# A change to a kernel

A Trainium2 kernel in raw Bass. Each change is traced through the code before it is run; then its result is given, and at the end why.

## The inputs

From the reference program:

~~~python
D_MODEL = 1024
BATCH = 1
SEQ = 256
DEPTH = 2
HEAD_DIM = 64
A_WIDTH = D_MODEL // 2
A_HEADS = A_WIDTH // HEAD_DIM
DILATED_BRANCHES = ((128, 1), (512, 4), (2048, 16))
BLOCK = 128
B_WIDTH = D_MODEL // 2
B_GROUPS = 4
B_GROUP_CH = B_WIDTH // B_GROUPS
CHUNK = 128
C_WIDTH = D_MODEL // 2
CONV_WIDTH = 31
D_WIDTH = D_MODEL // 2
D_HEADS = D_WIDTH // HEAD_DIM
N_BUCKETS = 32
MAX_DISTANCE = 2048
N_GROUPS = 4
EXPERTS_PER_GROUP = 4
N_EXPERTS = N_GROUPS * EXPERTS_PER_GROUP
EXPERT_TOP_K = 2
D_EXPERT = D_MODEL // 2
EPS = 1e-6
NEG = -1e30
N_EVEN = (DEPTH + 1) // 2
N_ODD = DEPTH // 2
DEPTH_2 = 1
GRID_W = 64
D_A = D_MODEL
A_BLOCKS = 16
A_BW = D_A // A_BLOCKS
CONV_W = 4
RG_C = 8.0
N_HEADS = 16
D_B = N_HEADS * HEAD_DIM
WIN_R = 8
WIN_C = 16
IN_SPLITS = (D_A, D_A, D_B, D_B, D_B, D_B, D_MODEL, D_MODEL)
IN_COLS = sum(IN_SPLITS)
_drawn_inputs = setup_inputs
def setup_inputs(seed=0):
    out = dict(first_inputs(seed))
    for name, value in second_inputs(seed + 1).items():
        if name != "x":
            out[name + "_2"] = value
    return out
def setup_inputs(seed=0):
    import zlib
    import numpy as np
    out = dict(_drawn_inputs(seed))
    spreads = {}
    factors = {'ev_gmlp_ln_g': 3.842,
     'ev_gmlp_ln_b': 8.0,
     'ev_b_s': 2.827,
     'od_b_dw': 7.937,
     'od_conv_ln_g': 2.678,
     'od_conv_ln_b': 8.0,
     'moe_b_group': 8.0,
     'moe_b_router': 8.0,
     'g_pre_2': 3.391,
     'b_r_f_2': 50.764,
     'b_i_f_2': 29.635,
     'b_r_b_2': 59.419,
     'b_i_b_2': 29.833,
     'rpb_2': 8.0,
     'g_final_2': 8.53,
     'conv_b_2': 4.234}
    for name, (base, spread) in spreads.items():
        noise = np.random.default_rng([zlib.crc32(name.encode()), seed]).standard_normal(out[name].shape)
        drawn = base * np.exp(spread * noise) if base else spread * noise
        out[name] = __import__('jax').numpy.asarray(drawn.astype(out[name].dtype))
    for name, factor in factors.items():
        out[name] = (out[name] * factor).astype(out[name].dtype)
    return out
~~~

## The kernel

This version passes the check below. Parts that the changes do not touch are left out, as marked.

~~~python
from contextlib import ExitStack
import numpy as np
import concourse.bass as bass
from concourse import mybir
F32 = mybir.dt.float32
BF16 = mybir.dt.bfloat16
I32 = mybir.dt.int32
ALU = mybir.AluOpType
ACT = mybir.ActivationFunctionType
AX = mybir.AxisListType.X
P = 128
D = 1024
KT = D // P
S = 256
# ... lines 15 to 35 left out
K_ID, K_GE, K_LT, K_ONE, K_NEG, K_NAM, K_IOTA, K_W = 0, 128, 256, 384, 512, 640, 704, 832
# ... lines 37 to 92 left out
def program(nc, a, out):
    ctx = ExitStack()
    with ctx:
        named = {}
        def sem(name):
            if name not in named:
                named[name] = ctx.enter_context(nc.semaphore(name))
            return named[name]
# ... lines 101 to 125 left out
        ps = [ctx.enter_context(nc.psum_tensor(f"bank{n}", [P, 512], F32)) for n in range(8)]
# ... lines 127 to 194 left out
        ident = kc[:, K_ID:K_ID + P]
        ge = kc[:, K_GE:K_GE + P]
        lt = kc[:, K_LT:K_LT + P]
        ones = kc[:, K_ONE:K_ONE + P]
# ... lines 199 to 306 left out
        def _(sp):
# ... lines 308 to 351 left out
        def _(pe):
# ... lines 353 to 392 left out
                if t:
                    mm.then_inc(unit_done if b else bank_full[k0], 1)
            def quarter_by_token(name, lhs, q):
                b, part = divmod(q, 2)
                if q == 0:
                    held[name] = weights()
                k0 = bank_of(name, b)
                for k in range(4 * part, 4 * part + 4):
                    mm = pe.matmul(ps[k0][:, :], lhs[:, k, b * P:(b + 1) * P], held[name][:, k, :],
                                   start=(k == 0), stop=(k == KT - 1))
                if part:
                    mm.then_inc(unit_done if b else bank_full[k0], 1)
            def by_token(name, lhs, middle=lambda: None, order=range(KT), arrived=lambda b, k: None):
                w = weights()
                for b in range(TT):
                    if b:
                        middle()
                    k0 = bank_of(name, b)
                    for i, k in enumerate(order):
                        arrived(b, k)
                        mm = pe.matmul(ps[k0][:, :], lhs[:, k, b * P:(b + 1) * P], w[:, k, :],
                                       start=(i == 0), stop=(i == KT - 1))
                    mm.then_inc(unit_done if b else bank_full[k0], 1)
            def group_main(group, parts=range(4)):
                bank, side = group_bank(group), group // 6
                for r in parts:
                    if r == 0 and group in (0, 6):
                        pe.wait_ge(sem("setup_ready"), 4 if group else 1)
                    elif r == 0:
                        pe.wait_ge(sem("ada_ready"), 4 * group)
                    w = weights(2048)
                    for k in (2 * r, 2 * r + 1):
                        for g in range(4):
                            mm = pe.matmul(bank[32 * g:32 * g + 32, :], c_rep[:, side, k, :],
                                           w[:, k % 2, 512 * g:512 * g + 512], start=(k == 0), stop=(k == KT - 1),
                                           tile_position=(0, 32 * g))
                    mm.then_inc(unit_done, 1)
            def group_whole(group, last):
                pe.wait_ge(sem("ada_ready"), 4 * group)
                pe.wait_ge(sem("modulation_summed"), summed_at(unit_of[f"ada{last}"]))
                part = sum_of(last)
                for g in range(4):
                    mm = pe.matmul(group_bank(group)[32 * g:32 * g + 32, :], ones[:, 0:32],
# ... lines 436 to 441 stand in the diff
                for c in range(4):
                    mm = pe.matmul(ps[4][:, 4 * c:4 * c + 4], part[:, c * P:(c + 1) * P], one_of_32,
                                   start=True, stop=True)
                mm.then_inc(sem("ada_cols_full"), 1)
            def last_columns():
                pe.wait_ge(sem("ada_ready"), 28)
                for n in (28, 29):
                    pe.wait_ge(sem("modulation_summed"), summed_at(unit_of[f"ada{n}"]))
                    part = sum_of(n)
                    for c in range(4):
                        o = 4 * (n - 28) + c
                        mm = pe.matmul(ps[4][:, o:o + 1], part[:, c * P:(c + 1) * P], ones[:, 0:1],
                                       start=True, stop=True)
                mm.then_inc(sem("ada_cols_full"), 1)
            def gate_row(name, b):
                if b == 0:
                    pe.wait_ge(sem("diag_ready"), "BD".index(name[-1]) + 1)
                k0 = bank_of(name, b)
                pe.matmul(ps[k0][:, :], ones, gate_diag[:, b * 512:(b + 1) * 512], start=True, stop=True)\
                  .then_inc(bank_full[k0], 1)
            def turn_x():
                pe.wait_ge(sem("xn_ready_act"), 1)
                pe.wait_ge(sem("xn_ready_dve"), 1)
                for b in range(4):
                    for k in (2 * b, 2 * b + 1):
                        for t in range(TT):
                            o = (k % 2) * S + t * P
                            mm = pe.transpose(ps[b][:, o:o + P], xn[:, t, k * P:(k + 1) * P], ident)
                    mm.then_inc(sem("turned"), 1)
            def turn_half(r, t, part):
                for k in range(4 * part, 4 * part + 4):
                    mm = pe.transpose(turned_bank(r, t, part)[:, k % 4 * P:k % 4 * P + P],
                                      xn[:, t, k * P:(k + 1) * P], ident)
                return mm
            def turn_tile(r, t):
                no = r - 1
                pe.wait_ge(sem("xn_dve"), 2 * no + t + 1)
                if t == 1:
                    pe.wait_ge(sem("xn_act"), no + 1)
                for part in range(2):
                    turn_half(r, t, part).then_inc(sem("tile_turned"), 1)
            def state_there(r):
                def arrived(k):
                    if r == 0:
                        engine, n = ("dve" if k % 4 >= 2 else "act"), 2 * (k // 4) + (k % 2 if k else 1)
                    else:
                        engine, n = ("act", k) if k < 4 else ("dve", k - 4)
                    pe.wait_ge(sem(f"hT_{engine}"), 4 * r + n + 1)
                return arrived
            def turn_rows(which, blocks):
                rows_wait(pe, which)
                for n, rows in blocks:
                    mm = pe.transpose(ps[5][:, n * P:n * P + rows], stage[0:rows, n, :], ident[0:rows, 0:rows])
                mm.then_inc(sem("cv_full"), 1)
            pe.wait_ge(sem("kc_loaded"), 16)
            turn_rows("urgent", ((0, P),))
            group_main(0, (0,))
            pe.wait_ge(sem("onehot_loaded"), 32)
            pe.wait_ge(sem("constants_ready"), 1)
            pe.matmul(ps[7][0:8, 0:384], rel_ext[0:64, :], onehot[0:64, :], start=True, stop=True)\
              .then_inc(sem("setup_full"), 1)
# ... lines 503 to 508 stand in the diff
            mm.then_inc(sem("setup_full"), 1)
# ... lines 510 to 515 stand in the diff
                ks, qs = ([v[64 * half:64 * half + 64, p, :] for half in range(2)] for v in (kT, qT))
                for half in range(2):
                    pe.matmul(ps[6 + half][:, 0:S], qs[half][:, P:S], ks[half], start=True, stop=True)
                for half in range(2):
                    pe.matmul(ps[6 + half][:, S:S + P], qs[half][:, 0:P], ks[half][:, 0:P], start=True, stop=True)\
                      .then_inc(sem("scores_full"), 1)
            def stick_scores(p):
                pe.wait_ge(sem("o_taken"), 8 if p < 3 else 10)
                banks = [stick_bank(2 * p + half) for half in range(2)]
                ks, qs = ([v[64 * half:64 * half + 64, p, :] for half in range(2)] for v in (kT, qT))
                for half in range(2):
                    pe.matmul(banks[half][:, 0:S], ks[half][:, 0:P], qs[half], start=True, stop=True)
                for half in range(2):
                    pe.matmul(banks[half][:, S:S + P], ks[half][:, P:S], qs[half][:, P:S], start=False, stop=True,
                              skip_group_check=True).then_inc(sem("scores_full"), 1)
            def stick_sums(p):
                for h in (2 * p, 2 * p + 1):
                    pe.wait_ge(sem("probs_ready"), 8 + h + 1)
                    sp_h, bank = sp_sb[:, h % 4, :], stick_bank(h)
                    pe.matmul(bank[:, 0:S], neg_ge, sp_h[:, 0:S], start=False, stop=True, skip_group_check=True)
                    pe.matmul(bank[:, S:S + P], neg_ge, sp_h[:, S:S + P], start=False, stop=True,
                              skip_group_check=True)
                    pe.matmul(bank[:, P:S], neg_ones, sp_h[:, S:S + P], start=False, stop=True,
                              skip_group_check=True).then_inc(sem("probsT_full"), 1)
            def stick_values(p):
                pe.wait_ge(sem("probsT_ready"), 8 + 2 * p + 2)
                bank = stick_bank(2 * p)
                outs = [bank[64 * half:64 * half + 64, 0:S] for half in range(2)]
                vs = [v_tok[:, :, 64 * (2 * p + half):64 * (2 * p + half) + 64] for half in range(2)]
                for half in range(2):
                    pe.matmul(outs[half], vs[half][:, 0, :], att_sb[:, half, 0:S], start=True, stop=True)
                for half in range(2):
                    mm = pe.matmul(outs[half][:, P:S], vs[half][:, 1, :], att_sb[:, half, S:S + P], start=False, stop=True,
                                   skip_group_check=True)
                mm.then_inc(sem("o_full"), 2)
            def pair_scores(p):
                if p:
                    pe.wait_ge(sem("max_ready"), 8 + 2 * p)
                for t in range(TT):
                    for half in range(2):
                        q, k = (v[64 * half:64 * half + 64, p % 4, :] for v in (qT, kT))
                        mm = pe.matmul(ps[6 + half][:, t * S:(t + 1) * S], q[:, t * P:(t + 1) * P], k,
                                       start=True, stop=True)
                        if t:
                            mm.then_inc(sem("scores_full"), 1)
            def turn_near(h):
# ... lines 562 to 567 left out
                for m, blk in enumerate((p[:, 0:P], p[:, S:S + P], p[:, P:S], p[:, S + P:2 * S])):
                    mm = pe.transpose(ps[5][:, m * P:(m + 1) * P], blk, ident)
                mm.then_inc(sem("probsT_full"), 1)
            def pair_values(p):
# ... lines 572 to 575 left out
                        c = 64 * (2 * p % 8 + half)
                        mm = pe.matmul(ps[4][64 * half:64 * half + 64, 0:S], v_tok[:, t, c:c + 64],
                                       near_prT[half][:, t * S:(t + 1) * S], start=(t == 0), stop=(t == TT - 1),
                                       skip_group_check=True)
                mm.then_inc(sem("o_full"), 2)
            def turn(h):
                pe.wait_ge(sem("probs_ready"), h + 1)
                if h % 2:
                    pe.wait_ge(sem("probsT_ready"), h)
                elif h:
                    pe.wait_ge(sem("o_taken"), h)
                p = pr[:, h % 2, :]
                for m, blk in enumerate((p[:, S:S + P], p[:, 0:P], p[:, P:S])):
                    mm = pe.transpose(ps[5][:, m * P:(m + 1) * P], blk, ident)
                mm.then_inc(sem("probsT_full"), 1)
            def values(p):
                pe.wait_ge(sem("probsT_ready"), 2 * p + 2)
                outs = [ps[5][64 * half:64 * half + 64, 0:S] for half in range(2)]
                vs = [v_tok[:, :, 64 * (2 * p + half):64 * (2 * p + half) + 64] for half in range(2)]
                for half in range(2):
                    pe.matmul(outs[half], vs[half][:, 0, :], dilated_prT[half][:, 0:S], start=True, stop=True)
                for half in range(2):
                    mm = pe.matmul(outs[half][:, P:S], vs[half][:, 1, :], dilated_prT[half][:, S:S + P], start=False,
                                   stop=True, skip_group_check=True)
                mm.then_inc(sem("o_full"), 2)
            def experts(layer):
                first = moe_start[layer]
                gate = ("gateB", "gateD")[layer]
                pe.wait_ge(sem("rw_loaded"), 16 * 7 * (layer + 1))
                group = ROUTED_GROUPS[layer]
                pe.wait_ge(sem("ada_ready"), 4 * group)
                for r in range(2):
                    for g in range(4):
                        state_there(2 * layer + 1)(4 * r + g)
                        mm = pe.matmul(ps[4][32 * g:32 * g + 32, 0:S], rw[:, 4 * r + g, :], hT[:, 4 * r + g, :],
                                       start=(r == 0), stop=(r == 1), tile_position=(0, 32 * g))
                mm.then_inc(sem("routing_sums_full"), 1)
                gate_row(gate, 0)
                pe.wait_ge(sem("constants_ready"), 2 * layer + 2)
                pe.wait_ge(sem("routed"), 4 * layer + 1)
                for t in range(TT):
                    mm = pe.matmul(ps[4][:, S + 20 * t:S + 20 * t + 20], logit_parts[:, t * P:(t + 1) * P], sel,
                                   start=True, stop=True)
                mm.then_inc(sem("routing_sums_full"), 1)
# ... lines 620 to 625 stand in the diff
                pe.matmul(ps[4][:, 400:416], ones, mask[:, 0, :], start=True, stop=False)
                pe.matmul(ps[4][:, 400:416], lt, mask[:, 1, :], start=False, stop=True)
                pe.matmul(ps[4][:, 416:432], ones, mask[:, 0, :], start=True, stop=False)
                pe.matmul(ps[4][:, 416:432], ones, mask[:, 1, :], start=False, stop=True)\
                  .then_inc(sem("routing_sums_full"), 1)
                group_main(group, (3,))
                def left_over():
                    pe.wait_ge(sem("ada_part_taken"), copied_at(group))
                    pe.wait_ge(sem("routed"), 4 * layer + 4)
                    pe.matmul(ps[5][:, 480:512], ones, rt[:, 576:608], start=True, stop=True)\
                      .then_inc(sem("over_full"), 1)
                def clear_sums():
                    taken(pe, gate)
                    pe.wait_ge(sem("constants_ready"), 2 * layer + 3)
                    zero = hidT[:, 0:2, :].rearrange("p a b -> p (a b)").bitcast(BF16)
                    for b in range(4):
                        mm = pe.matmul(ps[b][:, :], zero[:, 0:P], zero, start=True, stop=True, skip_group_check=True)
                def landed(m, j):
                    n = first + m
                    pe.wait_ge(loaded[n % RING], (j + (n // RING + 1)) * 16)
                done = PAIRS * layer
                def gather(j):
                    pe.wait_ge(sem("pick_ready"), j + (done + 1))
                    for b in range(2):
                        for k in range(4 * b, 4 * b + 4):
                            for t in range(TT):
                                mm = pe.matmul(ps[6 + b][:, (k % 4) * P:(k % 4 + 1) * P],
                                               xn[:, t, k * P:(k + 1) * P], pick[:, t, :],
                                               start=(t == 0), stop=(t == TT - 1))
                        mm.then_inc(sem("gather_full"), 1)
                def by_split(what, which, emit, order, ahead=None, first_uneven=None):
                    name = {n: f"{what}_{n}_of_{layer}" for n in ("rare", 1, 3, 2, "done")}
                    def usual():
                        with nc.body(name[2], valid_engines=[pe.engine]):
                            emit(2)
                            leaves = pe.br(name["done"])
                            if ahead is not None:
                                leaves.branch_hint(ahead)
                    def uneven(n):
                        with nc.body(name[n], valid_engines=[pe.engine]):
                            if n == 1 and first_uneven is not None:
                                here = first_uneven
                            else:
                                here = pe.mark_branch_hint_location()
# ... lines 670 to 683 left out
                def chunks(bank, lhs, k, m0, cut, n, start, stop):
                    s0 = (first + m0) % RING
                    for g in range(CHUNKS):
                        col, e = CHUNK * g, int(g >= n)
                        mm = pe.matmul(bank[col:col + CHUNK, :], lhs[:, k, col:col + CHUNK], ring[:, (s0 + e) % RING, cut],
                                       start=start, stop=stop, tile_position=(0, col))
                    return mm
                def gate_up(j, n):
                    pe.wait_ge(sem("x_cur_act"), j + (done + 1))
                    for bank, m0 in ((4, 0), (5, 2)):
                        landed(m0, j)
                        landed(m0 + 1, j)
                        for k in range(KT):
                            if bank == 4 and k == 4:
                                pe.wait_ge(sem("x_cur_dve"), j + (done + 1))
                            mm = chunks(ps[bank], x_cur, k, m0, slice(k * 512, k * 512 + 512), n,
# ... lines 700 to 714 left out
                def turn_hid(j):
                    pe.wait_ge(sem("hid_ready"), j + (done + 1))
                    for f in range(4):
                        mm = pe.transpose(ps[4][:, f * P:(f + 1) * P], hid.rearrange("p (a f) -> p f a", f=4)[:, f, :],
                                          ident)
                    mm.then_inc(sem("hidT_full"), 1)
                def turn_weights(j):
                    pe.wait_ge(sem("pick_g_ready"), j + (done + 1))
                    for t in range(TT):
                        mm = pe.transpose(ps[5][:, t * P:(t + 1) * P], pick_g[:, t, :], ident)
                    mm.then_inc(sem("gT_full"), 1)
                    pe.wait_ge(sem("late_ready"), layer + 1)
                    pe.reg_load(split_reg, split[0:1, layer, bass.ds(j + 1, 1)])
                    landed(4, j)
                    landed(5, j)
                    with pe.If(j < PAIRS - 1):
                        pe.wait_ge(sem("x_cur_act"), j + (done + 2))
                        pe.wait_ge(sem("x_cur_dve"), j + (done + 2))
                def down(j, n):
                    pe.wait_ge(sem("hidT_ready"), j + (done + 1))
                    for half in range(2):
                        for f in range(4):
                            mm = chunks(ps[6 + half], hidT, f, 4,
                                        slice(f * D + half * 512, f * D + half * 512 + 512), n,
                                        f == 0, f == 3)
                        if half == 0:
                            mm.then_inc(sem("down_full"), 1)
                        else:
                            mm.then_inc(unit_done, 2)
                clear_sums()
                pe.wait_ge(sem("pick_ready"), done + 1)
                pe.reg_load(split_reg, split[0:1, layer, 0:1])
                gather(0)
                left_over()
                with pe.Fori(0, PAIRS) as j:
                    which = pe.snap(split_reg)
                    pe.reg_alu(uneven_reg, split_reg, 1, ALU.bitwise_and)
                    ahead = pe.mark_branch_hint_location(uneven_reg)
                    later = []
                    by_split("gate_up", which, lambda n: gate_up(j, n), "usual first", ahead)
                    with pe.If(j > 0):
                        results(j - 1)
                    with pe.If(j < PAIRS - 1):
                        gather(j + 1)
                    turn_hid(j)
                    with pe.If(j > 0):
                        scatter(j - 1)
                    turn_weights(j)
                    by_split("down", which, lambda n: down(j, n), "usual first")
                    pe.wait_ge(sem("g_cur_ready"), j + (done + 1))
                group_columns(group)
                results(PAIRS - 1)
                scatter(PAIRS - 1)
                unit[0] = first + 6 * PAIRS
# ... lines 769 to 774 stand in the diff
                with nc.body(f"late_pe{layer}", valid_engines=[pe.engine]):
                    left_over_tokens(layer)
                nc.switch_bb(f"on_pe{layer}")
            def left_over_tokens(layer):
                r = 2 * layer + 2
                pe.wait_ge(sem("x_half"), 4 * r)
                pe.wait_ge(sem("ada_ready"), 4 * ROUTED_GROUPS[layer] + 4)
                late_experts(layer)
                pe.wait_ge(sem(f"late_xn{layer}"), 1)
                for t in range(TT):
                    for part in range(2):
                        mm = turn_half(r, t, part)
                mm.then_inc(sem(f"late_turned{layer}"), 1)
                pe.br(f"on_pe{layer}")
            def late_experts(layer):
                with pe.Fori(0, LATE) as j:
                    there = pe.value_load(late[0:1, layer, 0, bass.ds(j, 1)], min_val=0, max_val=1)
                    with pe.If(there > 0):
                        for m, w in enumerate(o_w[:2]):
                            pe.wait_ge(sem(f"o_loaded{layer}{m}"), j * 16 + 16)
                            wv = w.rearrange("p (k c) -> p k c", c=512)
                            for c in range(4):
                                for k in range(KT):
                                    mm = pe.matmul(ps[2 * m + c // 2][:, (c % 2) * S:(c % 2) * S + S],
                                                   wv[:, k, c * P:(c + 1) * P], hT[:, k, :],
                                                   start=(k == 0), stop=(k == KT - 1))
                        mm.then_inc(sem(f"o_hid_full{layer}"), 1)
                        pe.wait_ge(sem(f"o_hid_ready{layer}"), j + 1)
                        pe.wait_ge(sem(f"o_loaded{layer}2"), j * 16 + 16)
                        wv = o_w[2].rearrange("p (f c) -> p f c", c=D)
                        for t in range(TT):
                            for half in range(2):
                                for f in range(4):
                                    mm = pe.matmul(ps[4 + 2 * t + half][:, :], o_hidT[:, f, t * P:(t + 1) * P],
                                                   wv[:, f, half * 512:(half + 1) * 512],
                                                   start=(f == 0), stop=(f == 3))
                        mm.then_inc(sem(f"o_y_full{layer}"), 1)
                        pe.wait_ge(sem(f"o_y_taken{layer}"), j + 1)
            by_channel("ev0", hT, arrived=state_there(0))
            pe.wait_ge(sem("cv_ready"), 2)
            turn_rows("taps", ((2, 124), (3, 32)))
            by_channel("ev1", hT)
            def first_dilated():
                for name in ("ev0", "ev1"):
# ... lines 819 to 870 left out
            def mixed_products(r, near_there, far_sem, far_count, group):
# ... lines 872 to 875 left out
                def product(bank, tokens, w, start, done):
                    for k in range(4):
                        mm = pe.matmul(ps[bank][:, :], tokens[:, k, :], w[:, k, :], start=(start and k == 0), stop=(k == 3),
# ... lines 879 to 909 left out
            def late_products():
                near, far = slice(4, 8), slice(0, 4)
                def product(bank, tokens, w, start, done, by=1):
                    for k in range(4):
                        mm = pe.matmul(bank[:, :], tokens[:, k, :], w[:, k, :], start=(start and k == 0), stop=(k == 3),
# ... lines 915 to 949 left out
            def first_scores():
# ... lines 951 to 956 left out
                for ct in range(4):
                    mm = pe.matmul(ps[4][:, S:2 * S], ones, cacc[:, ct, :], start=(ct == 0), stop=(ct == 3))
# ... lines 959 to 968 left out
            for ct in range(4):
                mm = pe.matmul(ps[2][:, S:2 * S], ones, csq[:, ct, :], start=(ct == 0), stop=(ct == 3))
# ... lines 971 to 1048 left out
            def output_products():
                first_cols, last_cols = weights(), weights()
                def product(bank, tokens, w, start=True):
                    for k in range(4):
                        mm = pe.matmul(bank[:, :], tokens[:, k, :], w[:, k, :], start=(start and k == 0), stop=(k == 3),
# ... lines 1054 to 1074 left out
        def _(act):
# ... lines 1076 to 1083 left out
            act.preload_act_table(ACT.Silu)
            def cond(n, c0):
                return act.activation(c_rep[:, n, :, :], bc(cv[:, c0:c0 + KT].unsqueeze(2), [P, KT, 32]), ACT.Silu)
            act.wait_ge(sem("cv_full"), 1)
            act.copy(cv[:, 0:P], ps[5][:, 0:P]).then_inc(sem("cv_ready"), 1)
            act.wait_ge(sem("cv_ready"), 1)
# ... lines 1090 to 1193 left out
            def softplus_log(h):
                b = h % 4
                act.wait_ge(sem("abs_ready"), h + 1)
                step(act.activation(e_sb[:, b, :], e_sb[:, b, :], ACT.Exp))
                step.wait()
                act.activation(e_sb[:, b, :], e_sb[:, b, :], ACT.Ln, bias=1.0).then_inc(sem("log_ready"), 1)
# ... lines 1200 to 1203 left out
            def stick_out(p):
                act.wait_ge(sem("o_full"), 8 + 2 * p + 2)
                act.copy(oT[:, 4 + p, :], stick_bank(2 * p)[:, 0:S]).then_inc(sem("o_taken"), 2)
# ... lines 1207 to 1213 left out
            def pair_out(p):
                act.wait_ge(sem("o_full"), 16 + 2 * p + 2)
                act.copy(oT[:, p, :], ps[4][:, 0:S]).then_inc(sem("o_taken"), 2)
            def dilated_out(p):
                act.wait_ge(sem("o_full"), 2 * p + 2)
                act.copy(oT[:, p, :], ps[5][:, 0:S]).then_inc(sem("o_taken"), 2)
            def early_diagonals(name):
# ... lines 1221 to 1223 left out
                for k in range(KT):
                    ins = act.activation(gate_diag[:, k * P:(k + 1) * P], ident, ACT.Copy,
# ... lines 1226 to 1230 left out
            def experts(layer):
# ... lines 1232 to 1249 left out
                def pair(j, last=False):
                    act.wait_ge(unit_done, j * 6 + done_at(first + 1))
                    act.activation(silu_g, ps[4][:, :], ACT.Silu).then_inc(sem("silu_ready"), 1)
# ... lines 1253 to 1265 left out
            def late_experts(layer):
                with act.Fori(0, LATE) as j:
                    there = act.value_load(late[0:1, layer, 0, bass.ds(j, 1)], min_val=0, max_val=1)
                    with act.If(there > 0):
                        act.wait_ge(sem(f"o_hid_full{layer}"), j + 1)
                        for b in range(2):
                            ins = act.activation(o_silu[:, 2 * b:2 * b + 2, :],
                                                 ps[b][:, :].rearrange("p (a b) -> p a b", b=S), ACT.Silu)
                        ins.then_inc(sem(f"o_silu_ready{layer}"), 1)
            def left_over_tokens(layer):
                act.preload_act_table(ACT.Silu)
                late_experts(layer)
                act.preload_act_table(ACT.Sqrt)
# ... lines 1279 to 1288 left out
            act.wait_ge(sem("cv_full"), 2)
            act.copy(cv[:, P:CV_DW], ps[5][:, P:CV_DW]).then_inc(sem("cv_ready"), 1)
# ... lines 1291 to 1293 left out
            act.wait_ge(sem("cv_ready"), 2)
# ... lines 1295 to 1298 left out
            act.wait_ge(sem("cv_full"), 3)
            act.copy(cv[:, CV_DW:CV_DW + 124], ps[5][:, 2 * P:2 * P + 124])
            act.copy(cv[:, CV_CW2:CV_END], ps[5][:, 3 * P:3 * P + 32]).then_inc(sem("cv_ready"), 1)
# ... lines 1302 to 1321 left out
                    group_copy(1)
                    root(small[:, MV + 4:MV + 6], "ms_ready", "root_ready", 2)
                if p == 2:
                    both("ev3", uT, ACT.Gelu_apprx_tanh)
            def routed_norm(r):
                no = r - 1
                act.preload_act_table(ACT.Sqrt)
                halves = ((0, 1), (0, 0), (1, 0)) if r == 1 else ((1, 0), (0, 0), (0, 1))
                for n, (t, h) in enumerate(halves):
                    act.wait_ge(sem("x_half"), 4 * no + n + 1)
                    square_half(t, h, mix_squares)
                    if (t, h) == (0, r // 2):
                        act.wait_ge(sem("x_sum"), 4 * no + n + 1)
                        tile_root(0, no, sq(0, h))
                act.wait_ge(sem("x_half"), 4 * no + 4)
                square_half(1, 1, mix_squares)
                act.wait_ge(sem("x_sum"), 4 * no + 4)
                tile_root(1, no, sq(1, 1))
                second_tile(r)
                for t in range(TT):
                    tile_out(r, t)
                act.preload_act_table(ACT.Exp)
            act.wait_ge(sem("gmlp_ready"), 2)
            early_diagonals("gateB")
            routed_norm(1)
            experts(0)
            act.preload_act_table(ACT.Sqrt)
            some = late_flag(0)
            state_norm(2)
            go_on(0, some)
            for t in range(TT):
                tile_out(2, t)
            both("od0", aT)
            both("od1", glT, ACT.Tanh, 0.5)
            act.preload_act_table_set("natural_log_exp_and_others")
            both("od2", qT, scale=0.125)
            group_copy(4)
            both("od3", kT)
            group_copy(5)
            for h in range(3):
                softplus_log(h)
            take("od4", 0, v_tok[:, 0, :])
            softplus_log(3)
            take("od4", 1, v_tok[:, 1, :])
# ... lines 1366 to 1385 stand in the diff
                                     bias=cv[:, CV_LNB + ct:CV_LNB + ct + 1], scale=cv[:, CV_LNG + ct:CV_LNG + ct + 1])
            ins.then_inc(sem("conv_ready"), 1)
            early_diagonals("gateD")
            routed_norm(3)
            act.dma_start(fn_bc, a["final_norm_g"].partition_broadcast(P)).then_inc(sem("last_gains_loaded"), 16)
            experts(1)
            act.preload_act_table(ACT.Sqrt)
            some = late_flag(1)
            state_norm(4)
            go_on(1, some)
            for t in range(TT):
                tile_out(4, t)
            root(small[:, RSTD:RSTD + 2], "ms_ready", "root_ready", 4)
            for i, name in enumerate(("in0", "in1")):
                for b in range(2):
                    c = 4 * i + 2 * b
                    take(name, b, xa_raw[:, c:c + 2, 2:2 + S])
            both("in4", qT, scale=0.125)
            both("in6", kT)
            tokens("in8", v_tok)
            def half_tanh(name, dst, signal=None):
                for b in range(2):
                    if signal is None:
                        take(name, b, dst[:, 2 * b:2 * b + 2, :], ACT.Tanh, 0.5)
                        continue
                    src, _ = full_at(act, name, b)
                    act.activation(dst[:, 2 * b:2 * b + 2, :], src[:, :].rearrange("p (a b) -> p a b", b=S),
                                   ACT.Tanh, scale=0.5).then_inc(sem(signal), 1)
            def recurrence(ct, way):
                n = 2 * ct + way
                act.wait_ge(sem("rg_gates_full"), 2 * ct + 2)
                if ct:
                    act.wait_ge(sem("rg_scanned"), n - 1)
                t, t_i = rg_t[way], rg_ti[way]
                hr, hi = 16 + 16 * way + ct, 24 + 16 * way + ct
                step(act.activation(t, ps[4][:, way * S:way * S + S], ACT.Tanh, scale=0.5, bias=rgc[:, hr:hr + 1]))
                act.activation(t_i, ps[5][:, way * S:way * S + S], ACT.Tanh, scale=0.5, bias=rgc[:, hi:hi + 1])\
                   .then_inc(sem("rg_gates_taken"), 1)
                step.wait()
                c = 8 * way + ct
                step(act.activation(rg_decay[way], t, ACT.Exp, scale=rgt[:, c:c + 1], bias=rgt[:, c:c + 1]))
                step(act.activation(t, t, ACT.Tanh, scale=rgc[:, c:c + 1], bias=rgc[:, c:c + 1]))
            def recurrence_roots():
                step.wait()
                for way in range(2):
                    act.activation(rg_root[way], rg_t[way], ACT.Sqrt).then_inc(sem("rg_root_ready"), 1)
            def evict(name):
# ... lines 1433 to 1446 left out
                if name == "in9":
                    act.wait_ge(sem("o_full"), 16 + 8)
# ... lines 1449 to 1485 left out
            act.preload_act_table(ACT.Sqrt)
# ... lines 1487 to 1502 left out
        def _(dve):
# ... lines 1504 to 1717 left out
            def score_max(kind, ahead=0):
# ... lines 1719 to 1723 left out
                bank, p = ps[6 + n % 2], pr[:, n % 2, :]
# ... lines 1725 to 1736 left out
                for m, (cut, n_row, bias) in enumerate(both):
                    step(ttr(by_row(p[:, cut], n_row), by_row(bank[:, cut], n_row), bias, ALU.add, ALU.max, -3e38,
# ... lines 1739 to 1788 left out
            def late_list(layer):
# ... lines 1790 to 1792 left out
                step(dve.tensor_tensor_scan(place, ones[:, 0:EXPERTS], has, 0.0, ALU.mult, ALU.add))
# ... lines 1794 to 2026 left out
            dve.wait_ge(sem("cv_ready"), 2)
# ... lines 2028 to 2134 left out
            def times_gate_row(tmp, bank, half, read, count):
                dve.tensor_tensor(tmp, bank[:, :], gate_bc[:, half * 512:half * 512 + 512], ALU.mult).then_inc(read, 1)
# ... lines 2137 to 2144 left out
            def routing_constants():
                step(dve.tensor_tensor(sel, ident[:, 0:20], ident[:, 32:52], ALU.add))
                for g in (2, 3):
                    step.wait()
                    ins = dve.tensor_tensor(sel, sel, ident[:, 32 * g:32 * g + 20], ALU.add)
# ... lines 2150 to 2192 left out
            def routed_norm(r, beside_products):
# ... lines 2194 to 2201 left out
                bank = ps[2 * (n % 2)]
                step(dve.tensor_tensor(t0, bank[:, :], gate_bc[:, 512:1024], ALU.mult))
                times_gate_row(t1, bank, 0, sem("product_added"), 2 + 1)
# ... lines 2205 to 2253 left out
            dve.wait_ge(sem("cv_ready"), 3)
# ... lines 2255 to 2452 left out
            def add_product(t, h, bank, done=False):
                dve.wait_ge(sem("product_added"), n_added[0])
                v = half_of(x, t, h)
                ins = dve.tensor_tensor(v, v, bank[:, :], ALU.add)
# ... lines 2457 to 2535 left out
        def _(pool):
            step = Steps(pool, "pool_steps")
            sent = Steps(pool, "pool_sent", 16)
            def load_router(layer):
                with nc.allow_non_contiguous_dma(reason="rows of four logits"):
                    srcs = [a["moe_w_group"][layer]] + [a["moe_w_router"][layer, g] for g in range(4)]
                    for n, src in enumerate(srcs):
                        pool.dma_start(rw[:, :, 4 * n:4 * n + 4], src.rearrange("(p k) g -> p k g", p=P))\
                           .then_inc(sem("rw_loaded"), 16)
                pool.dma_start(rb[:, 0:4], a["moe_b_group"][layer].partition_broadcast(P))\
                   .then_inc(sem("rw_loaded"), 16)
                pool.dma_start(rb[:, 4:20], a["moe_b_router"][layer].rearrange("g e -> (g e)").partition_broadcast(P))\
                   .then_inc(sem("rw_loaded"), 16)
# ... lines 2549 to 2562 left out
            load_router(0)
# ... lines 2564 to 2591 left out
                    which = late[0:1, layer, 1, bass.ds(j, 1)] if not isinstance(j, int) else late[0:1, layer, 1, 0:1]
                    expert = pool.value_load(which, min_val=0, max_val=EXPERTS - 1)
                    for m, w in enumerate((a["moe_w_gate"], a["moe_w_up"], a["moe_w_down"])):
                        order = "e (k p) c -> p (e k) c" if m == 2 else "e (p k) c -> p (e k) c"
                        src = w[layer][bass.ds(expert, 1)].rearrange(order, p=P)
                        pool.dma_start(o_w[m].rearrange("p (k c) -> p k c", c=src.shape[2]), src)\
                            .then_inc(sem(f"o_loaded{layer}{m}"), 16)
                there = pool.value_load(late[0:1, layer, 0, 0:1], min_val=0, max_val=1)
                with pool.If(there > 0):
                    load(0)
                with pool.Fori(1, LATE) as j:
                    there = pool.value_load(late[0:1, layer, 0, bass.ds(j, 1)], min_val=0, max_val=1)
                    with pool.If(there > 0):
                        pool.wait_ge(sem(f"o_y_taken{layer}"), j)
                        load(j)
            def load_bias(pair):
                with nc.allow_non_contiguous_dma(reason="one row per query"):
                    for half, h in ((0, 0), (0, 1), (1, 0), (1, 1)):
                        src = bass.AP(rpb_dram.tensor, (2 * pair + h) * 7 * P + (1 - half) * P + 1,
                                      [[1, GRID], [P, 6], [1, GRID]])
                        dst = bias_n[64 * half:64 * half + 64, pair % 2, h, :].rearrange("p (i c) -> p i c", c=GRID)
                        pool.dma_start(dst, src).then_inc(sem(f"bias_n_loaded{pair % 2}"), 16)
            def load_gates(ct):
                for s_, name in enumerate(("w_r_f_2", "w_i_f_2", "w_r_b_2", "w_i_b_2")):
                    for half in range(2):
                        p0 = 64 * (half if s_ % 2 == 0 else 1 - half)
                        pool.dma_start(rg_w[p0:p0 + 64, ct % 2, s_, :], a[name][0, 2 * ct + half])\
                            .then_inc(sem(f"rg_w_loaded{ct % 2}"), 16)
            def turn_channels(ct):
                for p0 in (0, 64):
                    pool.dma_start(xc_turned[p0:p0 + 64, ct % 2, :], xc[64 - p0:P - p0, ct, :])\
                        .then_inc(sem(f"xc_turned_loaded{ct % 2}"), 16)
            pool.wait_ge(sem("ada_ready"), 8)
            broadcast_gate(0, mod[:, 16:24])
            affine_by_row(0)
            pool.wait_ge(sem("ada_ready"), 12)
            step(pool.memset(rpb_pad[0:16, :, :], 0.0))
            step.wait()
            with nc.allow_non_contiguous_dma(reason="short rows"):
                sent(pool.dma_start(rpb_pad[0:16, :, 48:79], a["rpb_2"][0, :, 4:11, :]))
            sent.wait()
            turned_row = bass.AP(rpb_pad.tensor, rpb_pad.offset + P - 1, [[rpb_pad.ap[0][0], 16], [P, 7], [-1, P]])
            step(pool.tensor_copy(rpb_back[0:16, :, :], turned_row))
            step.wait()
# ... lines 2636 to 2643 stand in the diff
                load_bias(n)
                load_gates(n)
            affine_by_row(1)
            overflow(1)
            pool.wait_ge(sem("xc_ready"), 1)
            for n in range(2):
                turn_channels(n)
            pool.wait_ge(sem("half_gate_ready"), 1)
            broadcast_gate(2, half_gate[:, :])
            for h in range(12):
                if h % 2 == 0:
                    pool.wait_ge(sem("max_ready"), 8 + h + 2)
                    load_bias(h // 2 + 2)
                if h < KT - 2:
                    pool.wait_ge(sem("rg_gates_full"), 2 * h + 2)
                    load_gates(h + 2)
                    turn_channels(h + 2)
_INS = ["x", "c", "rel_bias", "norm1_g", "norm2_g", "w_ada", "b_ada", "ev_w_in", "ev_w_out", "ev_gmlp_ln_g",
        "ev_gmlp_ln_b", "ev_w_s", "ev_b_s", "od_w_in", "od_w_out", "od_w_dw", "od_b_dw", "od_conv_ln_g",
        "od_conv_ln_b", "moe_w_group", "moe_b_group", "moe_w_router", "moe_b_router", "moe_w_gate", "moe_w_up",
        "moe_w_down", "final_norm_g", "c_2", "g_pre_2", "w_c_2", "b_c_2", "w_in_2", "conv_w_2", "conv_b_2",
        "w_r_f_2", "b_r_f_2", "w_i_f_2", "b_i_f_2", "lam_f_2", "w_r_b_2", "b_r_b_2", "w_i_b_2", "b_i_b_2",
        "lam_b_2", "rpb_2", "w_pa_2", "w_pb_2", "w_o_2", "g_final_2"]
def kernel(**inputs):
    import concourse.bacc as bacc
    from concourse.bass_utils import run_bass_kernel_spmd
    nc = bacc.Bacc("TRN2", target_bir_lowering=False, num_devices=1)
    main, early, onehot = tables()
    arrays = {name: np.ascontiguousarray(inputs[name]) for name in _INS}
    arrays |= {"k_main": main, "k_early": early, "k_onehot": onehot}
    sent, aps = {}, {}
    for name, v in arrays.items():
        sent[f"in_{name}"] = v
        aps[name] = nc.dram_tensor(f"in_{name}", v.shape, mybir.dt.from_np(v.dtype), kind="ExternalInput").ap()
    out = nc.dram_tensor("out_0", (1, S, D), F32, kind="ExternalOutput").ap()
    program(nc, aps, out)
    r = run_bass_kernel_spmd(nc, [sent], core_ids=[0])
    return r.results[0]["out_0"]
~~~

## The check

Each version is built for the chip and then run in the instruction-level simulator with its race detector on. The run must end, and the outputs must be finite and agree with the reference within bounds. A version can fail by a data race, a semaphore race, a deadlock, NaN or inf, wrong values, a read of memory that it has not written, or a refusal by the build. The simulator fills memory that was never written with NaN and refuses most reads of bytes that still belong to an earlier tile. The race detector takes semaphore waits and drains, with what follows from them, as order. Queue order serves between TensorE's matmuls and transposes, except in the row-tile case below; on another engine it does not order a compute instruction's write after an earlier compute instruction's read, whatever the distance. It also counts as data races, when nothing orders them, two engines on one PSUM bank and 32-partition quadrant, reads included; two matmuls from different row tiles of one tiling mode into one bank and quadrant; and two Pool instructions in which different Q7 cores both read or both write the same 16 partitions, the cores being counted from each operand's start partition. A wait on an engine's compute instruction covers its earlier compute instructions. Most reads of SBUF or PSUM bytes last written under another tensor's name are refused, padding included.

## Change 1, to the kernel above

~~~diff
--- before.py
+++ after.py
@@ -436,6 +436,9 @@
                                    part[:, 512 * g:512 * g + 512], start=True, stop=True, tile_position=(0, 32 * g))
                 mm.then_inc(sem("group_whole"), 1)
             one_of_32 = ident.rearrange("p (g r) -> p r g", r=32)[:, 0, :]
+            def keep_going(times, bank=4):
+                for _ in range(times):
+                    pe.matmul(ps[bank][:, 384:512], ones, ident, start=True, stop=True)
             def group_columns(group):
                 part = group_part(group)
                 pe.wait_ge(sem("ada_part_taken"), copied_at(group))
@@ -503,6 +506,7 @@
             group_main(0, (1,))
             turn_rows("norms", ((1, 116),))
             group_main(0, (2,))
+            keep_going(6, 6)
             pe.wait_ge(sem("ws_loaded"), 16)
             for g in range(4):
                 mm = pe.transpose(ps[6][:, g * P:(g + 1) * P], ws_raw[:, g, :], ident)
@@ -510,6 +514,7 @@
             turn_x()
             group_main(0, (3,))
             group_columns(0)
+            keep_going(6, 7)
             def scores(p):
                 if p:
                     pe.wait_ge(sem("max_ready"), 2 * p)
@@ -620,6 +625,7 @@
                 gate_row(gate, 1)
                 group_main(group, (2,))
                 pe.addr_align(256, 1, 0)
+                keep_going(6, 7)
                 pe.wait_ge(sem("routed"), 4 * layer + 3)
                 mask = rt[:, 512:512 + 32].rearrange("p (t e) -> p t e", e=EXPERTS)
                 pe.matmul(ps[4][:, 384:400], lt, mask[:, 0, :], start=True, stop=True)
@@ -769,6 +775,7 @@
             def state_turned(layer):
                 r = 2 * layer + 2
                 pe.addr_align(256, 0, 0)
+                keep_going((5, 13)[layer], 7)
                 for t in range(TT):
                     turn_tile(r, t)
                 pe.br_cond(pe.snap(split_reg) > 0, f"late_pe{layer}", f"on_pe{layer}")
@@ -1366,20 +1373,25 @@
             act.wait_ge(sem("conv_steps"), 2)
             act.activation(csq[:, :, :], cacc[:, :, :], ACT.Square).then_inc(sem("conv_ready"), 1)
             for p in range(4):
+                if p == 3:
+                    act.wait_ge(sem("o_full"), 8 + 2 * 2 + 2)
                 for h in (2 * p, 2 * p + 1):
                     stick_exp(h)
                 if p < 2:
                     softplus_log(2 * p + 4)
-                stick_out(p)
+                if p == 1:
+                    softplus_log(7)
                 if p == 3:
-                    act.preload_act_table(ACT.Silu)
-                if p < 2:
-                    softplus_log(2 * p + 5)
-                if p == 2:
+                    stick_out(2)
                     act.wait_ge(sem("ms_ready"), 3)
                     step(act.activation(crs, crs, ACT.Ln))
                     step.wait()
                     act.activation(crs, crs, ACT.Exp, scale=-0.5).then_inc(sem("root_ready"), 1)
+                if p != 2:
+                    stick_out(p)
+                if p == 0:
+                    softplus_log(5)
+            act.preload_act_table(ACT.Silu)
             act.wait_ge(sem("conv_steps"), 3)
             for ct in range(4):
                 ins = act.activation(oT[:, ct, :], cacc[:, ct, :], ACT.Silu,
@@ -2636,8 +2648,8 @@
             pool.dma_start(rpb_dram, rpb_back[0:16, :, :]).then_inc(sem("rpb_sent"), 16)
             pool.wait_ge(sem("rpb_sent"), 16)
             pool.wait_ge(sem("rb_used"), 1)
+            load_router(1)
             overflow(0)
-            load_router(1)
             pool.wait_ge(sem("ada_ready"), 20)
             broadcast_gate(1, mod[:, 64:72])
             for n in range(2):
~~~

### Trace

1. The hunks, in order.
- H1: new `keep_going(times, bank=4)`: matmuls `ones` × `ident` into `ps[bank][:, 384:512]`, `start=True, stop=True`, no wait, no increment.
- H2: `keep_going(6, 6)` before the `ws_raw` transposes into `ps[6]`.
- H3: `keep_going(6, 7)` after `group_columns(0)`.
- H4: `keep_going(6, 7)` in `experts`, before the wait `routed >= 4*layer+3`.
- H5: `keep_going((5, 13)[layer], 7)` in `state_turned`, before `turn_tile`.
- H6: ScalarE stick loop reordered: `stick_out(2)` moves into p = 3, `softplus_log(7)` moves ahead of `stick_out(1)`, a new wait on `o_full`, the `crs` steps move to p = 3, the Silu preload leaves the loop. Semaphores `o_full`, `o_taken`, `log_ready`, `ms_ready`, `root_ready`; buffers `e_sb`, `att_sb`, `oT`.
- H7: Pool runs `load_router(1)` before `overflow(0)`; `rw`, `rb`, `rw_loaded`.

2. H1, legality. `ones` and `ident` are [128, 128] slices of `kc` in SBUF. The output is 128 fp32 columns, bytes 1536 to 2047 of one bank. `pe.wait_ge(sem("kc_loaded"), 16)` heads the TensorE program and precedes every call. The Trainium skill, "PSUM — Partial Sum Buffer", states that a matmul with the first flag clears the written-bits of the whole bank on the quadrants it writes, here all four, and that two engines collide by bank and quadrant whatever the columns. Each call therefore raises two questions: is an accumulation open in that bank, and is another engine's access to it unordered?

3. H2, bank 6. The transposes that follow write `ps[6][:, g*P:(g+1)*P]` for g = 0 to 3, so g = 3 overwrites columns 384:512. The Trainium skill, "TensorE: Matmul & The Clock Gate", states that matmuls start and end in program order; all of these use 128 rows, so no row tiles differ. The only wait that the new matmuls jump is `ws_loaded`, a DMA into SBUF. Could `group_bank(0)` be bank 6, with group 0 open between parts 2 and 3? The transposes fill all 512 columns of bank 6 at that same point in the passing version, which would destroy the partial sums, so it is another bank. No hazard remains here.

4. H3, bank 7. Earlier `pe.matmul(ps[7][0:8, 0:384], rel_ext..., onehot...)` increments `setup_full`, and some engine reads that result on quadrant 0. The new writes miss columns 0:384, so the data survive. Is the read finished? Printed waits in between are `xn_ready_act`, `xn_ready_dve` and `ada_part_taken`; a wait on an engine's compute instruction covers its earlier compute instructions, so the read is covered if it precedes those increments. The reader's line is left out. Could `group_bank(0)` be bank 7? Group 0's first part opens before the `setup_full` matmul with `start=True` in bank 7 and continues after it; that would lose quadrant 0's sums in the passing version, so it is not.

5. H3, row tiles. The `setup_full` matmul uses rows 0:64 and the new ones use all 128 rows, so the tiling modes differ and queue order holds. `scores(0)` later writes `ps[7][:, 0:S]` and `[S:S+P]` with `start=True`, after the new matmuls in the queue.

6. H4, bank 7 in `experts`. Before it stand `state_there(2*layer+1)` waits on `hT_act` and `hT_dve` up to `4*r+3+1`: 8 for layer 0, 16 for layer 1. These cover both engines' last `hT` copies out of the turned banks, and all their earlier PSUM reads. `routed >= 4*layer+1` has also passed. Is a sum open in bank 7? `group_main(group, (2,))` precedes and `group_main(group, (3,))` follows with `start=False`; `gate_row(gate, 1)` has just filled `bank_of(gate, 1)`. `group_bank` and `bank_of` are left out. `gather(0)` writes banks 6 and 7 in full while `left_over` waits for `ada_part_taken` only afterwards, so the group's bank is neither 6 nor 7. The gate bank is released by `taken(pe, gate)` directly ahead of the clearing of banks 0 to 3; its number is not printed. `gather(0)` rewrites columns 384:512 of bank 7 at k = 7 with `start=(t == 0)`.

7. H5, bank 7 after the expert loop. `down(j, n)` writes `ps[6 + half]`, all columns. In the loop, `results(j - 1)` precedes `gather(j + 1)`, which overwrites banks 6 and 7; `results` likely carries a wait for the evacuation of the down outputs. After the loop `results(PAIRS - 1)` and `scatter(PAIRS - 1)` run before `state_turned`, so the last down output in bank 7 has been taken. The scatter's sums go to the banks zeroed by `clear_sums`, `ps[b]` for b in 0 to 3. With x read from those four, the turned banks are written only after `xn_dve`, which TensorE awaits after the 5 or 13 new matmuls. The bodies of `results` and `scatter` are left out.

8. H6, increment order. `log_ready` before: h = 4 (p = 0), 5, 6 (p = 1), 7. After: 4, then 5 after `stick_out(0)`, then 6 and 7 at p = 1. The order is unchanged. `o_taken` before: +2 at p = 0, 1, 2, 3, giving 10, 12, 14, 16. After: p = 0 gives 10, p = 1 gives 12, p = 2 none, p = 3 gives 14 by `stick_out(2)` and 16 by `stick_out(3)`. Same values in the same order.

9. H6, cycles. `softplus_log(7)` waits `abs_ready >= 8`, which needs `stick_scores(3)`; that waits `o_taken >= 10`, given at p = 0. So placing it before `stick_out(1)` closes no cycle on the printed lines. Does anything before `stick_exp(6)` need `o_taken >= 14`? `stick_sums(3)` waits `probs_ready >= 15, 16`, from `log_ready` 7 and 8, both given at p = 1. `stick_values(3)` waits `probsT_ready >= 16`. Neither names `o_taken`. The VectorE order around `abs_ready` is left out.

10. H6, `att_sb`. `stick_values(2)` reads `att_sb[:, half, :]`, and the next pair's probabilities overwrite it. The old guard was `stick_out(2)`'s wait `o_full >= 8+4+2 = 14`. The new line `act.wait_ge(sem("o_full"), 8 + 2 * 2 + 2)` is 14 too and stands before `stick_exp(6)`. For p = 1 and 2 the waits 10 and 12 in `stick_out(0)` and `stick_out(1)` still precede the exps.

11. H6, banks. `stick_out(2)` reads `stick_bank(4)` while TensorE may write `stick_bank(6)`. Scores for p < 3 share the wait 8 and p = 3 waits for `stick_out(0)`, so three pairs are live on separate banks and pair 3 reuses pair 0's. Bank of head 4 and bank of head 6 differ. `softplus_log(7)` uses `e_sb` slot 3, written by VectorE behind `abs_ready`. `root_ready` comes later but still before `conv_steps >= 3` is awaited; the Ln and Exp steps still precede the Silu preload.

12. H7. `load_router(1)` rewrites `rw` and `rb`. It now follows `pool.wait_ge(sem("rb_used"), 1)` directly. A use of `rb` adds the bias to logits, which come from the `sel` matmuls, after the `rw` matmuls behind `routing_sums_full`; both reads are covered. `rw_loaded` goes from 112 to 224 only after layer 0's wait for 112 has passed, by the same chain. The waits inside `overflow(0)` are no longer ahead, and none is needed for these two buffers.

13. Weighing. No step reached a failure. The riskiest new accesses are the unguarded writes to bank 7 in H3 and H5; H5 is closed by `results(PAIRS - 1)` preceding them, H3 by the `xn_ready` and `ada_part_taken` waits if the unprinted reader stands earlier. If a fault exists it is a PSUM bank race. The forecast is a pass.

Verdict before the run: it passes the check (chance of passing: 70 in 100).

### Result

The version passed the check.

## Why change 1 passed

A near version failed with a data race:

~~~text
PsumBankConflict: PSUM bank conflict (core 0): PE WRITE(bank5) and the earlier Activation READ(bank5) both use PSUM bank 5, partitions 0-31, and nothing orders them: the earlier instruction is Activation instruction #14 and engine PE is only synchronized with Activation instructions through #10.
Prior Instruction I-3615 : ACT TensorCopy wait:S[cv_full]>=2 out=[dt.float32@cv_set+128:[[400, 128], [1, 116]]] in=[dt.float32@bank5_set+128:[[512, 128], [1, 116]]]  update:S[cv_ready]++1
[cut]
~~~

From that version to this one:

~~~diff
--- before.py
+++ after.py
@@ -507,5 +507,5 @@
             turn_rows("norms", ((1, 116),))
             group_main(0, (2,))
-            keep_going(6, 5)
+            keep_going(6, 6)
             pe.wait_ge(sem("ws_loaded"), 16)
             for g in range(4):
@@ -514,7 +514,6 @@
             turn_x()
             group_main(0, (3,))
-            keep_going(2, 5)
             group_columns(0)
-            keep_going(6, 5)
+            keep_going(6, 7)
             def scores(p):
                 if p:
@@ -627,5 +626,5 @@
                 group_main(group, (2,))
                 pe.addr_align(256, 1, 0)
-                keep_going(6)
+                keep_going(6, 7)
                 pe.wait_ge(sem("routed"), 4 * layer + 3)
                 mask = rt[:, 512:512 + 32].rearrange("p (t e) -> p t e", e=EXPERTS)
@@ -777,5 +776,5 @@
                 r = 2 * layer + 2
                 pe.addr_align(256, 0, 0)
-                keep_going((5, 13)[layer])
+                keep_going((5, 13)[layer], 7)
                 for t in range(TT):
                     turn_tile(r, t)
~~~

`keep_going` carries no wait, so each call is safe only if waits that TensorE has already passed cover the accesses to the bank it names. The rule comes from the check and from the Trainium skill, "PSUM — Partial Sum Buffer": two engines collide by bank and quadrant, whatever the columns. Message and page agree: the copy reads `bank5_set+128`, 116 columns (128 to 243); the filler writes 384:512.

The tightest place is the call after `group_main(0, (2,))`. Just before it, `turn_rows("norms", ((1, 116),))` increments `cv_full` to 2, and ScalarE runs `act.copy(cv[:, P:CV_DW], ps[5][:, P:CV_DW])`, which is I-3615. The first TensorE wait that covers that copy is the one for `xn_ready_act` in `turn_x()`; the wait on its own increment, `pe.wait_ge(sem("cv_ready"), 2)`, comes after `by_channel("ev0", ...)`, ahead of the passing kernel's next printed bank 5 write, `turn_rows("taps", ...)`. The near version put `keep_going(6, 5)` into that window; the message has TensorE synchronized through #10 and the copy at #14. The message as cut does not name the write; this call, the first of three on bank 5, is likely.

`keep_going(6, 6)` keeps it right: the `ws_raw` transposes write bank 6 next, behind only `ws_loaded`, so no engine read of bank 6 is open there. The chip: not run.

The trace in hindsight. Step 4's list of printed waits omits `ws_loaded`, a wait on a DMA, which does not change its conclusion. Step 3 decided it: it closed the call at which the near version likely failed, from the transposes following behind `ws_loaded` alone, though it never noted that bank 5 was busy there. The counts recompute: `hT` waits 8 and 16, `o_taken` 10 to 16, `o_full` 14, `rw_loaded` 112 and 224. Steps 3, 4, 6, 7, 9, 10, 11 and 12 rested on left-out lines or inference: `group_bank`, the `setup_full` reader, `bank_of`, `results`, the VectorE order at `abs_ready`, `stick_exp`, `stick_bank`, the incrementer of `rb_used`. Step 9 left `ms_ready` untraced. The pass settles, for this simulated run, that the bank 7 writes are ordered and the ScalarE reorder closes no cycle.

To carry over. When a filler matmul without waits is added, find the last ScalarE or VectorE access to its PSUM bank, in any columns, and confirm that TensorE has already passed a wait covering that access.
